# A change to a kernel

A Trainium2 kernel in raw Bass. Each change is traced through the code before it is run; then its result is given, and at the end why.

## The inputs

From the reference program:

~~~python
D_MODEL = 1024
BATCH = 1
SEQ = 512
DEPTH = 1
GRID_W = 64
F32 = jnp.float32
EPS = 1e-6
HY_WIDTH = D_MODEL // 4
NA_HEAD_DIM = 64
NA_WIDTH = D_MODEL // 2
NA_HEADS = NA_WIDTH // NA_HEAD_DIM
POOL_WIDTH = D_MODEL // 4
POOL_WINDOWS = (2, 4, 8, 16)
POOL_GROUPS = len(POOL_WINDOWS)
POOL_GROUP_DIM = POOL_WIDTH // POOL_GROUPS
IN_WIDTH = 3 * HY_WIDTH + 3 * NA_WIDTH + POOL_WIDTH
SHORT_CONV = 3
FILTER_EMB = 33
FILTER_BANDS = (FILTER_EMB - 1) // 2
FILTER_HIDDEN = 64
DECAY_FAST = 0.3
DECAY_SLOW = 1.5
DECAY_TARGET = 1e-2
NA_KH_MAX = 8
NA_KW = 16
N_EXPERTS = 16
EC_CAPACITY = 2
EXPERT_FF = 2 * D_MODEL
PLE_DIM = 256
GDN_HEADS = 4
GDN_DK = 128
GDN_DV = 128
CONV_WIDTH = 4
MLSTM_HEADS = 4
MLSTM_DQK = 64
MLSTM_DV = 128
CHUNK = 64
D_FF = -(-(8 * D_MODEL) // (3 * 256)) * 256
GDN_QK = GDN_HEADS * GDN_DK
GDN_V = GDN_HEADS * GDN_DV
ML_QK = MLSTM_HEADS * MLSTM_DQK
ML_V = MLSTM_HEADS * MLSTM_DV
CONV_CH = 2 * GDN_QK + GDN_V
NORM_EPS = 1e-6
def setup_inputs(seed=0):
    out = dict(first_inputs(seed))
    for name, value in second_inputs(seed + 1).items():
        if name != "x":
            out[name + "_2"] = value
    return out
def setup_inputs(seed=0):
    import zlib
    import numpy as np
    out = dict(_drawn_inputs(seed))
    spreads = {}
    factors = {'hy_short_b': 2.855,
     'hy_f_b1': 2.999,
     'hy_f_b2': 3.029,
     'hy_f_freq': 4.141,
     'na_rpb': 3.772,
     'mix_norm_g': 2.669,
     'norm2_g': 4.101,
     'gdn_norm_2': 4.219,
     'ml_i_bias_2': 200.0,
     'ml_norm_2': 3.859,
     'g_ple_2': 136.068,
     'g_ffn_2': 2.78}
    for name, (base, spread) in spreads.items():
        noise = np.random.default_rng([zlib.crc32(name.encode()), seed]).standard_normal(out[name].shape)
        drawn = base * np.exp(spread * noise) if base else spread * noise
        out[name] = __import__('jax').numpy.asarray(drawn.astype(out[name].dtype))
    for name, factor in factors.items():
        out[name] = (out[name] * factor).astype(out[name].dtype)
    return out
~~~

## The kernel

This version passes the check below. Parts that the changes do not touch are left out, as marked.

~~~python
from contextlib import ExitStack
import numpy as np
# ... lines 3 to 8 stand in the diff
P = 128
D = 1024
L = 512
NT = L // P
KD = D // P
EPS = 1e-6
HY, NAW, PW = D // 4, D // 2, D // 4
NH, HD = 8, 64
# ... lines 17 to 26 left out
NE, CAP, FF = 16, 64, 2048
# ... lines 28 to 31 left out
DFF = 2816
NFT = DFF // P
# ... lines 34 to 38 left out
R = 4
WCH = 2048
# ... lines 41 to 52 left out
C_UP = C_OUT2 + N_OUT2
C_DOWN = C_UP + N_UP
C_PLE = C_DOWN + N_DOWN
C_PG = C_PLE + N_PLE
N_CHUNKS = C_PG + N_PG
COLS = {}
def lay_columns():
# ... lines 60 to 66 stand in the diff
    return at
N_COLS = lay_columns()
ROW = {"gdn": (0, 128), "mln": (128, 512), "alog": (640, 4), "dtb": (644, 4), "ib": (648, 4), "fb": (652, 4)}
# ... lines 70 to 90 left out
        SHARED_AT[_name] = (_sem, _base)
        _base += _count
# ... lines 93 to 98 stand in the diff
        def S(name):
            sem = SHARED_AT[name][0] if name in SHARED_AT else name
            if sem not in named:
                named[sem] = ctx.enter_context(nc.semaphore(sem))
            return named[sem]
        def nth(name, n):
            return SHARED_AT[name][1] + n
        def view(start, *dims):
            n = int(np.prod(dims))
            v = arena[:, start:start + n]
            if len(dims) == 2:
                v = v.rearrange("p (a b) -> p a b", b=dims[1])
# ... lines 111 to 116 stand in the diff
        ones = view(8320, P)
        utri = view(8448, P)
# ... lines 119 to 121 left out
        grow = view(9600, D)
        stat = view(10624, 400)
        wring = [view(11024 + WCH * s, WCH) for s in range(R)]
        B = 11024 + WCH * R
        def col(name, i=0, p0=0, p1=P):
            c = COLS[name] + i
            return cols[p0:p1, c:c + 1]
# ... lines 129 to 131 left out
        def slot(c):
            return wring[c % R]
# ... lines 134 to 175 left out
        h2 = view(M0, NT, D)
        onehot = view(M0 + 4096, NT, NE * CAP)
# ... lines 178 to 189 left out
        rankc = view(M0 + 14016, NT, NE)
        iota = view(M0 + 14080, CAP)
        lg = view(M0 + 14144, NT, NE)
# ... lines 193 to 219 left out
        T0 = B + 20480
        def tmp(i, n=1):
            return view(T0 + 512 * i, 512 * n)
# ... lines 223 to 229 left out
            def wait(self, n=None):
                self.eng.wait_ge(S(self.name), self.n if n is None else n)
# ... lines 232 to 257 left out
        def wait_chunk(pe, c):
            pe.wait_ge(S(f"chunk_in{c % R}"), 16 * (c // R + 1))
        junk = view(T0 + 12288, D)
        blk = grow[:, 0:7 * P].rearrange("p (l c) -> p l c", c=P)
# ... lines 262 to 267 left out
        dec = tmp(21)
        dms = tmp(22)
        moff = [tmp(20), tmp(21)]
        xw = [tmp(22), tmp(23)]
        tin = view(B, 4, 512)
        tit = view(B + 2048, 4, 512)
        wneg = view(B + 8192, 4, 512)
# ... lines 275 to 280 stand in the diff
        expo = view(T0 + 2048, 1280)
        den = gsm[:, 16:32]
        oTa = view(B + 4096, 4, L)
# ... lines 284 to 289 stand in the diff
        nstat = [stat[:, 256 + 4 * i:260 + 4 * i] for i in range(5)]
        hstat = stat[:, 280:312]
        r_both = stat[:, 320:328]
        r13 = stat[:, 328:332]
        def norm_squares(act, norm, ready, step):
            for i in range(NT + 1):
                if i < NT:
                    act.wait_ge(S(ready), step(i))
                    if NT * norm + i:
                        act.wait_ge(S("norm_sq"), NT * norm + i)
                    act.activation(junk, x_res[:, i, :], ACT.Square, accum_out=nstat[norm][:, i:i + 1])\
                        .then_inc(S("norm_sq"), 1)
                if i:
                    act.wait_ge(S("norm_var"), NT * norm + i)
                    v = nstat[norm][:, i - 1:i]
                    act.activation(v, v, ACT.Sqrt).then_inc(S("norm_sd"), 1)
        def norm_var(dve, norm, i):
            dve.wait_ge(S("norm_sq"), NT * norm + i + 1)
            v = nstat[norm][:, i:i + 1]
            dve.tensor_scalar(v, v, 1.0 / D, EPS, ALU.mult, ALU.add).then_inc(S("norm_var"), 1)
        def norm_rstd(dve, own, norm, i):
            dve.wait_ge(S("norm_sd"), NT * norm + i + 1)
            v = nstat[norm][:, i:i + 1]
# ... lines 313 to 332 stand in the diff
                    norm_var(dve, norm, i)
                norm_rstd(dve, own, norm, i)
                dve.tensor_scalar(hn[:, i, :], x_res[:, i, :], nstat[norm][:, i:i + 1], None, ALU.mult)\
                    .then_inc(S("norm_scaled"), 1)
        def norm_turn_dve(dve, norm, gain):
            for k in range(1, KD, 2):
                dve.wait_ge(S("norm_turned"), KD * (norm - N3) + k + 1)
                dve.tensor_scalar(hT[:, k, :], bank[7][:, :], col(gain, k), None, ALU.mult).then_inc(S("norm_tv"), 1)
        def hv(v, h):
            return v[:, P * h:P * h + P]
        def second_pool(pool):
            pool.wait_ge(S("y_part"), NE * NFC)
# ... lines 345 to 352 stand in the diff
                    u = 4 * l + n
                    if u >= 2:
                        pool.wait_ge(S("x_filled" if u - 2 >= 4 else "t_made"), u - 2 - 3 if u - 2 >= 4 else u - 1)
                    pool.tensor_tensor(out=moff[n % 2].rearrange("p (h c) -> p h c", c=P),
                                       in0=maT[:, n, :].rearrange("p (h c) -> p h c", c=P),
                                       in1=blk[:, l, :].unsqueeze(1).to_broadcast([P, 4, P]), op=ALU.mult)\
                        .then_inc(S("moff_made"), 1)
        def second_pe(pe, mm, turn):
            norm_turn_pe(pe, turn, N3)
            pe.wait_ge(S("wg_in"), 16)
# ... lines 363 to 380 left out
            def aside(j):
                v, half = j // 2, j % 2
# ... lines 383 to 581 left out
            for c in range(N_OUT2 // 2):
# ... lines 583 to 585 left out
                for i in range(NT):
                    u = 4 * c + i
                    if u >= 4:
                        pe.wait_ge(S("out2_added"), u - 3)
                    for k in range(KD):
# ... lines 591 to 626 stand in the diff
            for u in range(8):
                i, n = u // 2, u % 2
                if u >= 4:
                    pe.wait_ge(S("pw_made"), u - 3)
                for k in range(2):
                    last = mm(bank[4 + u % 4][:, :], pT[:, k, P * i:P * i + P], w[:, k, 512 * n:512 * n + 512],
# ... lines 633 to 636 left out
            pe.wait_ge(S("down_added"), 8)
# ... lines 638 to 647 left out
        def second_dve(dve, own):
            stt = dve.scalar_tensor_tensor
            tt = dve.tensor_tensor
            ts = dve.tensor_scalar
            dve.wait_ge(S("gfirst_in"), 16)
            for i in range(NT):
                dve.wait_ge(S("first_sq"), i + 1)
                tt(out=x_res[:, i, :], in0=x_res[:, i, :], in1=grow, op=ALU.mult).then_inc(S("xg_made"), 1)
# ... lines 656 to 859 left out
            for c in range(N_OUT2 // 2):
                for i in range(NT):
                    dve.wait_ge(S("out2_filled"), 4 * c + i + 1)
                    xs = x_res[:, i, 512 * c:512 * c + 512]
                    tt(out=xs, in0=xs, in1=bank[4 + i][:, :], op=ALU.add).then_inc(S("out2_added"), 1)
# ... lines 865 to 888 stand in the diff
            for c in range(4):
                for i in range(NT):
                    u = 4 * c + i
                    dve.wait_ge(S("pg_copied"), u + 1)
                    g = tmp(u % 4)[:, 0:256]
                    own(tt(out=g, in0=g, in1=pw[:, i, 256 * c:256 * c + 256], op=ALU.mult))
                    own.wait()
                    xs = x_res[:, i, 256 * c:256 * c + 256]
# ... lines 897 to 903 stand in the diff
                norm_rstd(dve, own, NO, i)
                stt(out=hn[:, i, :], in0=x_res[:, i, :], scalar=nstat[NO][:, i:i + 1], in1=grow, op0=ALU.mult,
                    op1=ALU.mult).then_inc(S("out_made"), 1)
        def second_act(act, own):
            fn = act.activation
            for i in range(NT + 1):
                for which in range(2):
# ... lines 911 to 913 left out
                    if which == 0:
                        act.wait_ge(S("sc_added"), 8 * (NE - 1) + 2 * t + 4)
# ... lines 916 to 918 left out
                    if t:
                        act.wait_ge(S("norm_sq" if which else "first_sq"), t)
                    fn(sq, x_res[:, t, :], ACT.Square, accum_out=stat[:, 312 + 4 * which + t:313 + 4 * which + t])\
                        .then_inc(S("norm_sq" if which else "first_sq"), 1)
            act.wait_ge(S("norm_var"), NT)
# ... lines 924 to 926 left out
            for i in range(NT):
                act.wait_ge(S("norm_scaled"), i + 1)
                fn(x_res[:, i, :], x_res[:, i, :], ACT.Copy, scale=r_both[:, i:i + 1]).then_inc(S("x_first"), 1)
# ... lines 930 to 1025 left out
            for n in range(4):
                act.wait_ge(S("oa_filled"), n + 1)
                fn(oa[:, n, :], bank[n % 2][:, :], ACT.Copy).then_inc(S("oa_made"), 1)
# ... lines 1029 to 1031 left out
            fn(emcol.rearrange("p i h -> p (i h)"), bank[2][:, 16:32], ACT.Exp, scale=-1.0).then_inc(S("em_made"), 1)
# ... lines 1033 to 1043 left out
            def turned_out(u):
                act.wait_ge(S("oT_filled"), u + 1)
                fn((oTa, oTb)[u // 4][:, u % 4, :], bank[4 + u % 2][:, :], ACT.Copy).then_inc(S("oT_made"), 1)
            for h in range(MH):
                act.wait_ge(S("mx_made"), 4 * h + 4)
                fn(expo, expo, ACT.Exp, scale=-1.0).then_inc(S("me_made"), 1)
# ... lines 1050 to 1058 left out
            head_roots(1)
            for f in range(13, 16):
                gate_out(f)
# ... lines 1062 to 1077 stand in the diff
                i, n = u // 2, u % 2
                act.wait_ge(S("ple_filled"), u + 1)
                fn(pw[:, i, 512 * n:512 * n + 512], bank[4 + u % 4][:, :], ACT.Copy).then_inc(S("pw_made"), 1)
            norm_turn_act(act, N5, "gple")
            for c in range(4):
                for i in range(NT):
# ... lines 1084 to 1087 left out
                    fn(tmp(u % 4)[:, 0:256], bank[i][:, 0:256], ACT.Sigmoid).then_inc(S("pg_copied"), 1)
# ... lines 1089 to 1091 left out
        def _(sp):
            def chunk(c):
                if c >= R:
                    name, v = used[c - R]
                    sp.wait_ge(S(name), v)
                sp.dma_start(slot(c), wpack[c]).then_inc(S(f"chunk_in{c % R}"), 16)
            xT = A["xT"].rearrange("(k p) t -> p k t", p=P)
            sp.dma_start(hT[:, 0:4, :], xT[:, 0:4]).then_inc(S("xT_in0"), 16)
            sp.dma_start(view(8192, 3 * P + P), A["consts"]).then_inc(S("cols_in"), 16)
            sp.dma_start(hT[:, 4:8, :], xT[:, 4:8]).then_inc(S("xT_in1"), 16)
            sp.dma_start(cols[:, 0:N_COLS], A["cols"]).then_inc(S("cols_in"), 16)
# ... lines 1103 to 1108 left out
            sp.wait_ge(S("proj_filled"), 20)
            sp.dma_start(x_res, A["x"].rearrange("(i p) d -> p i d", p=P)).then_inc(S("x_in"), 16)
            for i in range(3):
                sp.wait_ge(S("proj_copied"), 16 + i + 2)
                sp.dma_start(vb_[0:64, i, :], va[64:P, i, :]).then_inc(S("vb_in"), 16)
                sp.dma_start(vb_[64:P, i, :], va[0:64, i + 1, :]).then_inc(S("vb_in"), 16)
# ... lines 1115 to 1119 left out
            def expert_chunk(e, c):
                s = 3 * (c % 2)
                sp.dma_start(mslot[s].rearrange("p (k n) -> p k n", n=FC), g_v[e, c]).then_inc(S(f"ew_in{s}"), 16)
                sp.dma_start(mslot[s + 1].rearrange("p (k n) -> p k n", n=FC), u_v[e, c]).then_inc(S(f"ew_in{s + 1}"), 16)
            def expert_down(e, c):
                s = 3 * (c % 2) + 2
                sp.dma_start(mslot[s].rearrange("p (k n) -> p k n", n=D), d_v[e, c]).then_inc(S(f"ew_in{s}"), 16)
            sp.wait_ge(S("out1_filled"), 8)
# ... lines 1128 to 1130 left out
            def refill(e, steps):
                for kind, c in steps:
                    if kind == "u":
                        sp.wait_ge(S("ab_filled"), e * NFC + (c + 1))
                        expert_chunk(e + (c + 2) // NFC, (c + 2) % NFC)
                    else:
                        sp.wait_ge(S("y_part"), e * NFC + (c + 1))
# ... lines 1138 to 1140 left out
            refill(NE - 1, (("u", 0), ("u", 1), ("d", 0), ("d", 1)))
            sp.wait_ge(S("y_part"), NE * NFC)
            sp.dma_start(wg, A["w_gates"].rearrange("(k p) n -> p k n", p=P)).then_inc(S("wg_in"), 16)
            for c in range(C_QKV, N_CHUNKS):
                if c >= C_QKV + R:
                    name, v = used[c - R]
# ... lines 1147 to 1154 stand in the diff
            sp.wait_ge(S("stored"), 16 * NT)
        @block.gpsimd
        def _(pool):
            own = Own(pool, "pool_own")
            pool.dma_start(pos, A["pos"]).then_inc(S("fnet_in"), 16)
            pool.dma_start(fw1, A["fw1"]).then_inc(S("fnet_in"), 16)
            pool.dma_start(fw2, A["fw2"]).then_inc(S("fnet_in"), 16)
            pool.dma_start(fwo, A["fwo"]).then_inc(S("fnet_in"), 16)
            pool.dma_start(decay[:, 0, :], A["deltas"].partition_broadcast(P)).then_inc(S("fnet_in"), 16)
            pool.dma_start(rows, A["rows"].partition_broadcast(P)).then_inc(S("rows_in"), 16)
            pool.dma_start(invc, A["invc"]).then_inc(S("rows_in"), 16)
            pool.dma_start(pwbd, A["pwbd"].rearrange("a p d -> p a d")).then_inc(S("rows_in"), 16)
            pool.memset(qz, 0.0).then_inc(S("qz_zero"), 1)
            mask = stat[:, 0:3 * KC].rearrange("p (a b) -> p a b", b=KC)
            pool.dma_start(mask, A["mask"]).then_inc(S("mask_in"), 16)
# ... lines 1170 to 1174 left out
            for a in range(3):
                w0 = 16 + KOFF[a]
                for h in range(NH):
# ... lines 1178 to 1180 left out
                    pool.tensor_tensor(out=dst, in0=src, in1=m, op=ALU.add).then_inc(S("bias_made"), 1)
# ... lines 1182 to 1187 left out
            pool.dma_start(cosm, A["cosm"].rearrange("(i p) k -> p i k", p=P)).then_inc(S("four_in"), 16)
            pool.dma_start(sinm, A["sinm"].rearrange("(i p) k -> p i k", p=P)).then_inc(S("four_in"), 16)
# ... lines 1190 to 1195 left out
            for m in range(2):
# ... lines 1197 to 1211 left out
                for p0, s in halves:
                    q = slice(p0, p0 + 64)
                    own(pool.tensor_tensor(out=pooled[q, m, :], in0=s[q, mid], in1=invc[q, m, :], op=ALU.mult))
                own.wait()
                pool.tensor_tensor(out=pooled[:, m, :], in0=pooled[:, m, :], in1=u[:, mid], op=ALU.subtract)\
# ... lines 1217 to 1225 stand in the diff
            oh = onehot.rearrange("p i (e s) -> p i e s", s=CAP)
            def weigh_choice(e):
                for half in range(2):
                    pool.tensor_tensor(out=pg[:, :, 64 * half:64 * half + 64],
                                       in0=oh[:, :, bass.ds(e, 1), :].rearrange("p i e s -> p i (e s)"),
# ... lines 1231 to 1236 stand in the diff
            second_pool(pool)
        @block.tensor
        def _(pe):
            mm = nc.tensor.matmul
            turn = nc.tensor.transpose
# ... lines 1242 to 1383 left out
            for c in range(N_OUT1 // 2):
# ... lines 1385 to 1387 left out
                for i in range(NT):
                    u = 4 * c + i
                    if u >= 4:
                        pe.wait_ge(S("out1_added"), u - 3)
# ... lines 1392 to 1407 stand in the diff
                              start=k == 0, stop=k == KD - 1)
            last.then_inc(S("lg_filled"), 1)
            pe.wait_ge(S("aff_made"), nth("aff_made", 1))
            for i in range(NT):
                last = turn(bank[7][0:NE, P * i:P * i + P], aff[:, i, :], ident)
            last.then_inc(S("aff_turned"), 1)
            pe.wait_ge(S("rank_made"), nth("rank_made", 1))
# ... lines 1415 to 1420 stand in the diff
                for k in range(KD):
                    for i in range(NT):
                        last = mm(bank[3][:, CAP * k:CAP * k + CAP], h2[:, i, P * k:P * k + P],
                                  onehot[:, i, bass.ds(e * CAP, CAP)], start=i == 0, stop=i == NT - 1)
# ... lines 1425 to 1431 left out
            def expert(e, first=False, final=False):
# ... lines 1433 to 1485 left out
                for i in range(NT):
                    last = turn(bank[6][:, P * i:P * i + P], pg[:, i, :], ident)
                last.then_inc(S("gt_filled"), 1)
                if not final:
# ... lines 1490 to 1495 stand in the diff
            expert(NE - 1, final=True)
            pe.wait_ge(S("gt_made"), NE)
            pe.wait_ge(S("y_copied"), NE * 2)
            scatter(NE, range(8))
            second_pe(pe, mm, turn)
# ... lines 1501 to 1513 left out
        def _(dve):
# ... lines 1515 to 1517 left out
            ts = dve.tensor_scalar
            for k in range(KD):
# ... lines 1520 to 1523 left out
                tt(out=hyt[:, k % 2, :], in0=hT[:, k, :], in1=hT[:, k, :], op=ALU.mult).then_inc(S("sq1_made"), 1)
            dve.wait_ge(S("sq1_summed"), KD)
            ts(hyt[:, 0, :], bank[0][:, :], 1.0 / D, EPS, ALU.mult, ALU.add).then_inc(S("var1_made"), 1)
# ... lines 1527 to 1596 left out
            def attend(n):
# ... lines 1598 to 1604 left out
                dve.tensor_reduce(out=sneg[:, 2 * n:2 * n + 2], in_=sc[n % 3].rearrange("p (h k) -> p h k", h=2),
                                  axis=AX.X, op=ALU.max, negate=True).then_inc(S("neg_made"), 1)
# ... lines 1607 to 1645 left out
            for j in range(NT):
                ts(ona[:, j, :], ona[:, j, :], nrs[:, j:j + 1], None, ALU.mult).then_inc(S("on_made"), 1)
            dve.wait_ge(S("x_in"), 16)
            for c in range(N_OUT1 // 2):
                for i in range(NT):
                    u = 4 * c + i
                    dve.wait_ge(S("out1_filled"), u + 1)
                    xs = x_res[:, i, 512 * c:512 * c + 512]
                    tt(out=xs, in0=xs, in1=bank[i][:, :], op=ALU.add).then_inc(S("out1_added"), 1)
            v2 = stat[:, 236:240]
            r2 = stat[:, 240:244]
            dve.wait_ge(S("n2sq_made"), nth("n2sq_made", NT))
            ts(v2, v2, 1.0 / D, EPS, ALU.mult, ALU.add).then_inc(S("n2var_made"), 1)
# ... lines 1659 to 1677 stand in the diff
            own(dve.reciprocal(rmx, rmx))
            own.wait()
            tt(out=aff, in0=lg, in1=rmx.unsqueeze(2).to_broadcast([P, NT, NE]), op=ALU.mult).then_inc(S("aff_made"), 1)
            dve.wait_ge(S("aff_turned"), nth("aff_turned", 1))
            w16 = work[0:NE, :]
            top = stat[0:NE, 248:256]
# ... lines 1684 to 1692 left out
            own(dve.tensor_tensor_scan(out=rank[0:NE, :], data0=sel[0:NE, :], data1=sel[0:NE, :], initial=0.0,
                                       op0=ALU.add, op1=ALU.bypass))
            own.wait()
            own(tt(out=rank[0:NE, :], in0=rank[0:NE, :], in1=sel[0:NE, :], op=ALU.mult))
            own.wait()
            ts(rank[0:NE, :], rank[0:NE, :], -1.0, None, ALU.add).then_inc(S("rank_made"), 1)
# ... lines 1699 to 1710 stand in the diff
                dve.wait_ge(S("silu_made"), e * NFC + (c + 1))
                dve.wait_ge(S("hid_turned"), e * NFC + (c + 1))
                tt(out=hid[c % 2], in0=silu[c % 2], in1=bank[c % 2][:, 256:512], op=ALU.mult).then_inc(S("h_made"), 1)
            def add_scattered(e, us):
                for u in us:
                    i, n = u // 2, u % 2
                    dve.wait_ge(S("sc_filled"), e * 8 + (u - 7))
                    xs = x_res[:, i, 512 * n:512 * n + 512]
                    tt(out=xs, in0=xs, in1=bank[6 + u % 2][:, :], op=ALU.add).then_inc(S("sc_added"), 1)
# ... lines 1720 to 1734 left out
        def _(act):
# ... lines 1736 to 1741 left out
            for i in (3, 2, 1, 0):
                fn(decay[:, i, :], decay[:, 0, :], ACT.Exp, scale=col("negt", i)).then_inc(S("decay_made"), 1)
            act.wait_ge(S("angle_made"), 1)
            fn(fh, fa, ACT.Sin).then_inc(S("fh_made"), 1)
            def proj_out(u):
# ... lines 1747 to 1752 left out
                elif u < 10:
# ... lines 1754 to 1756 left out
                    for hh in range(2):
                        q = slice(64 * hh, 64 * hh + 64)
                        last = fn(qz[q, 2 * m + hh, :].rearrange("p (c r) -> p r c", r=ROWS), grid[q], ACT.Copy,
                                  scale=HD ** -0.5)
# ... lines 1761 to 1805 left out
            for n in range(16):
# ... lines 1807 to 1811 left out
                fn(pt[n % 3], bank[n % 2][:, :], ACT.Copy).then_inc(S("pt_copied"), 1)
# ... lines 1813 to 1830 left out
            for i in range(NT):
                act.wait_ge(S("out1_added"), 5 + i)
                if i:
                    act.wait_ge(S("n2sq_made"), nth("n2sq_made", i))
                fn(sqd, x_res[:, i, :], ACT.Square, accum_out=v2[:, i:i + 1]).then_inc(S("n2sq_made"), 1)
            act.wait_ge(S("n2var_made"), nth("n2var_made", 1))
# ... lines 1837 to 1843 stand in the diff
                act.wait_ge(S("xs_filled"), e + 1)
                fn(xsT.rearrange("p k s -> p (k s)"), bank[3][:, :], ACT.Copy).then_inc(S("xs_made"), 1)
            def expert(e, final=False):
                def silu_of(c):
                    act.wait_ge(S("ab_filled"), e * NFC + (c + 1))
                    act.wait_ge(S("h_made"), e * NFC + (c + 1))
                    fn(silu[c % 2], bank[c % 2][:, 0:256], ACT.Silu).then_inc(S("silu_made"), 1)
                def turned(c):
                    act.wait_ge(S("hid_turned"), e * NFC + (c + 3))
                    fn(hidT[c % 2], bank[2][:, 256 * (c % 2):256 * (c % 2) + 256], ACT.Copy).then_inc(S("hidT_made"), 1)
# ... lines 1854 to 1862 left out
                fn(gt, bank[6][:, :], ACT.Copy).then_inc(S("gt_made"), 1)
# ... lines 1864 to 1866 left out
                fn(ysb[:, 0:512], bank[4][:, :], ACT.Copy).then_inc(S("y_copied"), 1)
# ... lines 1868 to 1872 left out
def tables():
# ... lines 1874 to 1899 left out
    blk = np.zeros((P, 7, P), f)
# ... lines 1901 to 1903 left out
    return dict(blk=blk, cosm=cosm, sinm=sinm, consts=consts.astype(f), invc=inv.reshape(P, 2 * L), mask=mask, pos=pos,
                deltas=deltas, wk=wk, negt=-t[:, 0], iota=np.arange(CAP, dtype=f))
def lay_out(a):
# ... lines 1907 to 1915 left out
    parts = [chunks(np.concatenate([hy, q, k, pu, v], 1), 256), chunks(a["w_out"][0], 256)]
# ... lines 1917 to 1933 left out
    def put(name, v):
        v = np.asarray(v).reshape(-1)
        if v.size < P:
            v = np.pad(v, (0, P - v.size))
        n = v.size // P
        cols[:, COLS[name]:COLS[name] + n] = v.reshape(n, P).T
    put("norm1", a["norm1_g"])
    for i in range(3):
        put(f"hw{i}", a["hy_short_w"][0, i])
    put("hb", a["hy_short_b"])
    put("skip", a["hy_skip"])
    put("pscale", a["pool_scale"])
    put("mixg", a["mix_norm_g"])
    put("gmix2", a["g_mix_2"])
# ... lines 1948 to 1953 stand in the diff
    put("freq", a["hy_f_freq"])
    put("wk", c["wk"])
    put("negt", c["negt"])
    put("alt2", 2.0 * (-1.0) ** np.arange(P))
# ... lines 1958 to 1989 left out
~~~

## The check

Each version is built for the chip and then run in the instruction-level simulator with its race detector on. The run must end, and the outputs must be finite and agree with the reference within bounds. A version can fail by a data race, a semaphore race, a deadlock, NaN or inf, wrong values, a read of memory that it has not written, or a refusal by the build. The simulator fills memory that was never written with NaN and refuses most reads of bytes that still belong to an earlier tile. The race detector takes semaphore waits and drains, with what follows from them, as order. Queue order serves between TensorE's matmuls and transposes, except in the row-tile case below; on another engine it does not order a compute instruction's write after an earlier compute instruction's read, whatever the distance. It also counts as data races, when nothing orders them, two engines on one PSUM bank and 32-partition quadrant, reads included; two matmuls from different row tiles of one tiling mode into one bank and quadrant; and two Pool instructions in which different Q7 cores both read or both write the same 16 partitions, the cores being counted from each operand's start partition. A wait on an engine's compute instruction covers its earlier compute instructions. Most reads of SBUF or PSUM bytes last written under another tensor's name are refused, padding included.

## Change 1, to the kernel above

~~~diff
--- before.py
+++ after.py
@@ -3,6 +3,7 @@
 import concourse.bass as bass
 from concourse import mybir
 F32 = mybir.dt.float32
+F32R = mybir.dt.float32r
 ACT = mybir.ActivationFunctionType
 ALU = mybir.AluOpType
 AX = mybir.AxisListType
@@ -60,7 +61,7 @@
     at = 0
     for name, n in (("norm1", 8), ("hw0", 6), ("hw1", 6), ("hw2", 6), ("hb", 6), ("skip", 2),
         ("pscale", 2), ("mixg", 8), ("gmix2", 8), ("cw0", 12), ("cw1", 12),
-                    ("cw2", 12), ("cw3", 12), ("gffn", 8), ("gple", 8), ("fb1", 1), ("fb2", 1),
+                    ("cw2", 12), ("cw3", 12), ("gffn", 8), ("gple", 8), ("norm2", 8), ("fb1", 1), ("fb2", 1),
                     ("freq", 1), ("wk", 4), ("negt", 4), ("alt2", 1)):
         COLS[name] = at
         at += n
@@ -93,6 +94,7 @@
 def program(nc, A, out):
     ctx = ExitStack()
     with ctx:
+        arena_at = -(-nc.sbuf_base // 32) * 32
         arena = ctx.enter_context(nc.sbuf_tensor("arena", [P, 53200], F32))
         bank = [ctx.enter_context(nc.psum_tensor(f"bank{i}", [P, 512], F32)) for i in range(8)]
         named = {}
@@ -111,6 +113,8 @@
             elif len(dims) == 3:
                 v = v.rearrange("p (a b c) -> p a b c", b=dims[1], c=dims[2])
             return v
+        def rounded(name, start, n):
+            return nc.alloc_sbuf_tensor_at(name, [P, n], F32R, offset=arena_at + 4 * start)[:, :]
         x_res = view(0, NT, D)
         hT = view(4096, KD, L)
         ident = view(8192, P)
@@ -275,6 +279,12 @@
         vnew = [tmp(20), tmp(21)]
         state = tmp(22)
         egl = gsm[:, 0:16]
+        hlo = [rounded(f"input_rest{k}", T0 + 512 * k, L) for k in range(KD)]
+        hhi = [rounded(f"input_rounded{k}", 4096 + 512 * k, L) for k in range(KD)]
+        wlo = [rounded(f"weight_rest{i}", 11024 + WCH * i, WCH) for i in range(R)]
+        whi = [rounded(f"weight_rounded{i}", T0 + 4096 + WCH * i, WCH) for i in range(R)]
+        ahi = [rounded(f"hidden_rounded{k}", B + 512 * k if k < 8 else B + 13312 + 512 * k, L) for k in range(NFT)]
+        fsilu = [view(B + 16384 + 512 * i, 512) for i in range(2)]
         brbank = [bank[3], bank[6], bank[0], bank[1]]
         sg = [view(T0 + 4096 + 512 * f, 512) for f in range(16)]
         brow, arow, mrow, mxrow = (view(T0 + 512 * i, L) for i in range(4))
@@ -284,6 +294,7 @@
         oTb = view(B + 6144, 4, L)
         mixed = view(B + 8192, KD, L)
         actT = view(B + 4096, NFT, L)
+        alo = [rounded(f"hidden_rest{k}", B + 4096 + 512 * k, L) for k in range(NFT)]
         pT = view(B + 15360, 2, L)
         pw = view(B + 4096, NT, D)
         N3, N4, N5, NO = range(4)
@@ -313,20 +324,31 @@
             own(dve.reciprocal(v, v))
             own.wait()
         def norm_turn_pe(pe, turn, norm):
-            half = KD // 2 * (norm - N3)
+            done = (0, KD // 2, KD // 2 + KD)[norm]
             pe.wait_ge(S("norm_scaled"), NT * (norm - N3) + NT)
             for k in range(KD):
-                if k >= 2:
-                    pe.wait_ge(S("norm_ta" if k % 2 == 0 else "norm_tv"), half + k // 2)
+                if k >= 2 and norm == N4:
+                    pe.wait_ge(S("norm_tv"), done + k - 1)
+                elif k >= 2:
+                    pe.wait_ge(S("norm_ta" if k % 2 == 0 else "norm_tv"), done + k // 2)
                 for i in range(NT):
                     last = turn(bank[6 + k % 2][:, P * i:P * i + P], hn[:, i, P * k:P * k + P], ident)
                 last.then_inc(S("norm_turned"), 1)
-            pe.wait_ge(S("norm_ta"), half + KD // 2)
-            pe.wait_ge(S("norm_tv"), half + KD // 2)
+            pe.wait_ge(S("norm_ta"), done + (KD if norm == N4 else KD // 2))
+            pe.wait_ge(S("norm_tv"), done + (KD if norm == N4 else KD // 2))
         def norm_turn_act(act, norm, gain):
             for k in range(0, KD, 2):
                 act.wait_ge(S("norm_turned"), KD * (norm - N3) + k + 1)
                 act.activation(hT[:, k, :], bank[6][:, :], ACT.Copy, scale=col(gain, k)).then_inc(S("norm_ta"), 1)
+        def split_turn_act(act, gain):
+            for k in range(KD):
+                act.wait_ge(S("norm_turned"), KD * (N4 - N3) + k + 1)
+                act.activation(hhi[k], bank[6 + k % 2][:, :], ACT.Copy, scale=col(gain, k)).then_inc(S("norm_ta"), 1)
+        def split_turn_dve(dve, gain):
+            for k in range(KD):
+                dve.wait_ge(S("norm_ta"), KD // 2 + k + 1)
+                dve.scalar_tensor_tensor(out=hlo[k], in0=bank[6 + k % 2][:, :], scalar=col(gain, k),
+                                         in1=hhi[k], op0=ALU.mult, op1=ALU.subtract).then_inc(S("norm_tv"), 1)
         def norm_scale(dve, own, norm):
             for i in range(NT):
                 if i == NT - 1:
@@ -345,8 +367,8 @@
             pool.memset(mqz, 0.0).then_inc(S("mq_zero"), 1)
             pool.memset(mv.rearrange("p i (h d) -> p (i h) d", d=129)[:, :, 128:129], 1.0).then_inc(S("mv_one"), 1)
             pool.wait_ge(S("xg_made"), NT)
-            pool.dma_start(blk, A["blk"]).then_inc(S("blk_in"), 16)
-            pool.wait_ge(S("blk_in"), 16)
+            pool.dma_start(blk, A["blk"]).then_inc(S("gfirst_in"), 16)
+            pool.wait_ge(S("gfirst_in"), 32)
             pool.wait_ge(S("prep_done"), 4)
             for l in range(7):
                 for n in range(4):
@@ -591,36 +613,44 @@
                         last = mm(bank[4 + i][:, :], mixed[:, k, P * i:P * i + P], w[:, :, k, :], start=k == 0, stop=k == KD - 1)
                     last.then_inc(S("out2_filled"), 1)
             norm_turn_pe(pe, turn, N4)
-            def up_tile(c, ic, f2, done):
+            def up_tile(c, parts, f2, done):
                 for which in range(2):
-                    pe.wait_ge(S(f"chunk_in{(c + which) % R}"), ic)
-                    w = slot(c + which).rearrange("p (k n) -> p k n", n=256)
+                    pe.wait_ge(S("wlo_made"), parts + which)
+                    wh = whi[(c + which) % R].rearrange("p (k n) -> p k n", n=256)
+                    wl = wlo[(c + which) % R].rearrange("p (k n) -> p k n", n=256)
+                    m = slice(P * f2, P * f2 + P)
                     if which == 0:
                         pe.wait_ge(S("act_made"), done)
                     for k in range(KD):
-                        last = mm(bank[2 * which + f2][:, :], w[:, k, P * f2:P * f2 + P], hT[:, k, :],
-                                  start=k == 0, stop=k == KD - 1)
+                        b = bank[2 * which + f2][:, :]
+                        mm(b, wl[:, k, m], hhi[k], start=k == 0, stop=False)
+                        mm(b, wh[:, k, m], hlo[k], start=False, stop=False)
+                        last = mm(b, wh[:, k, m], hhi[k], start=False, stop=k == KD - 1)
                     last.then_inc(S("up_filled"), 1)
             pe.sem_inc(S("act_made"), 2)
             with pe.Fori(0, NFT // 4) as r:
                 for q in range(4):
-                    c = C_UP + 2 * (q // 2)
-                    up_tile(c, r * 16 + 16 * (c // R + 1), q % 2, r * 4 + (q + 1))
+                    up_tile(C_UP + 2 * (q // 2), r * 4 + (2 * (q // 2) + 1), q % 2, r * 4 + (q + 1))
             for q in range(NFT % 4):
-                c = C_UP + NFT // 4 * 4
-                up_tile(c, 16 * (c // R + 1), q % 2, NFT // 4 * 4 + q + 1)
+                up_tile(C_UP + NFT // 4 * 4, NFT // 4 * 4 + 1, q % 2, NFT // 4 * 4 + q + 1)
             pe.wait_ge(S("act_made"), NFT + 2)
             for n in range(2):
                 for d in range(6):
                     c = C_DOWN + 6 * n + d
-                    wait_chunk(pe, c)
-                    w = slot(c).rearrange("p (k n) -> p k n", n=512)
-                    for k in range(4 * d, min(4 * d + 4, NFT)):
+                    ks = range(4 * d, min(4 * d + 4, NFT))
+                    pe.wait_ge(S("wlo_made"), NFT + 6 * n + d + 1)
+                    if n == 0:
+                        pe.wait_ge(S("alo_made"), ks[-1] + 1)
+                    wh = whi[c % R].rearrange("p (k n) -> p k n", n=512)
+                    wl = wlo[c % R].rearrange("p (k n) -> p k n", n=512)
+                    for k in ks:
                         for i in range(NT):
-                            last = mm(bank[4 * (1 - n) + i][:, :], actT[:, k, P * i:P * i + P], w[:, k - 4 * d, :],
-                                      start=k == 0, stop=k == NFT - 1)
+                            b, t = bank[4 * (1 - n) + i][:, :], slice(P * i, P * i + P)
+                            mm(b, alo[k][:, t], wh[:, k - 4 * d, :], start=k == 0, stop=False)
+                            mm(b, ahi[k][:, t], wl[:, k - 4 * d, :], start=False, stop=False)
+                            last = mm(b, ahi[k][:, t], wh[:, k - 4 * d, :], start=False, stop=k == NFT - 1)
                     last.then_inc(S("down_chunk"), 1)
-            pe.wait_ge(S("pT_in"), 16)
+            pe.wait_ge(S("wg_in"), 48)
             pe.wait_ge(S("down_added"), 4)
             wait_chunk(pe, C_PLE)
             w = slot(C_PLE).rearrange("p (k n) -> p k n", n=1024)
@@ -865,24 +895,55 @@
                     if c == 1 and i:
                         norm_var(dve, N4, i - 1)
             norm_scale(dve, own, N4)
-            norm_turn_dve(dve, N4, "gffn")
+            split_turn_dve(dve, "gffn")
+            def weight_rests(c, n):
+                for which in range(2):
+                    dve.wait_ge(S("whi_made"), n + which)
+                    w = slot(c + which)
+                    tt(out=wlo[(c + which) % R], in0=w, in1=whi[(c + which) % R], op=ALU.subtract)\
+                        .then_inc(S("wlo_made"), 1)
             def act_tile(f, f2, filled, silus):
                 dve.wait_ge(S("up_filled"), filled)
                 dve.wait_ge(S("fsilu_made"), silus)
-                tt(out=f, in0=tmp(f2), in1=bank[2 + f2][:, :], op=ALU.mult).then_inc(S("act_made"), 1)
+                tt(out=f, in0=fsilu[f2], in1=bank[2 + f2][:, :], op=ALU.mult).then_inc(S("act_made"), 1)
+            weight_rests(C_UP, 1)
             with dve.Fori(0, NFT // 4) as r:
                 for q in range(4):
+                    if q == 0:
+                        weight_rests(C_UP + 2, r * 4 + 3)
+                    if q == 2:
+                        weight_rests(C_UP, r * 4 + 5)
                     act_tile(actT[:, bass.ds(r * 4 + q, 1), :].rearrange("p a t -> p (a t)"), q % 2,
                              r * 8 + (2 * q + 2), r * 4 + (q + 1))
+            def down_rests(n, d):
+                j = 6 * n + d
+                if n == 0:
+                    for k in range(4 * d, min(4 * d + 4, NFT)):
+                        dve.wait_ge(S("ahi_made"), k + 1)
+                        tt(out=alo[k], in0=actT[:, k, :], in1=ahi[k], op=ALU.subtract)\
+                            .then_inc(S("alo_made"), 1)
+                dve.wait_ge(S("whi_made"), NFT + j + 1)
+                w = slot(C_DOWN + j)
+                tt(out=wlo[(C_DOWN + j) % R], in0=w, in1=whi[(C_DOWN + j) % R], op=ALU.subtract)\
+                    .then_inc(S("wlo_made"), 1)
+            def add_down(n, i):
+                xs = x_res[:, i, 512 * n:512 * n + 512]
+                tt(out=xs, in0=xs, in1=bank[4 * (1 - n) + i][:, :], op=ALU.add).then_inc(S("down_added"), 1)
+            down_rests(0, 0)
             for f in range(NFT // 4 * 4, NFT):
                 act_tile(actT[:, f, :], f % 2, 2 * f + 2, f + 1)
-            for n in range(2):
-                dve.wait_ge(S("down_chunk"), 6 * n + 6)
-                for i in range(NT):
-                    xs = x_res[:, i, 512 * n:512 * n + 512]
-                    tt(out=xs, in0=xs, in1=bank[4 * (1 - n) + i][:, :], op=ALU.add).then_inc(S("down_added"), 1)
-                    if n == 1 and i:
-                        norm_var(dve, N5, i - 1)
+            for j in range(1, 8):
+                down_rests(j // 6, j % 6)
+            dve.wait_ge(S("down_chunk"), 6)
+            for i in range(NT):
+                add_down(0, i)
+            for j in range(8, 12):
+                down_rests(j // 6, j % 6)
+            dve.wait_ge(S("down_chunk"), 12)
+            for i in range(NT):
+                add_down(1, i)
+                if i:
+                    norm_var(dve, N5, i - 1)
             norm_scale(dve, own, N5)
             norm_turn_dve(dve, N5, "gple")
             dve.wait_ge(S("pw_made"), 8)
@@ -897,7 +958,7 @@
                     tt(out=xs, in0=xs, in1=g, op=ALU.add).then_inc(S("pg_added"), 1)
                     if c == 3 and i:
                         norm_var(dve, NO, i - 1)
-            dve.wait_ge(S("gfin_in"), 16)
+            dve.wait_ge(S("wg_in"), 48)
             for i in range(NT):
                 if i == NT - 1:
                     norm_var(dve, NO, i)
@@ -1062,16 +1123,39 @@
             for u in range(4, 8):
                 turned_out(u)
             norm_squares(act, N4, "out2_added", lambda i: 5 + i)
-            norm_turn_act(act, N4, "gffn")
+            split_turn_act(act, "gffn")
+            def round_weights(c, loads):
+                for which in range(2):
+                    act.wait_ge(S(f"chunk_in{(c + which) % R}"), loads * 16)
+                    fn(whi[(c + which) % R], slot(c + which), ACT.Copy).then_inc(S("whi_made"), 1)
             def up_silu(f2, filled, made):
                 act.wait_ge(S("up_filled"), filled)
                 act.wait_ge(S("act_made"), made)
-                fn(tmp(f2), bank[f2][:, :], ACT.Silu).then_inc(S("fsilu_made"), 1)
+                fn(fsilu[f2], bank[f2][:, :], ACT.Silu).then_inc(S("fsilu_made"), 1)
+            round_weights(C_UP, C_UP // R + 1)
             with act.Fori(0, NFT // 4) as r:
                 for q in range(4):
+                    if q == 0:
+                        round_weights(C_UP + 2, r + ((C_UP + 2) // R + 1))
+                    if q == 2:
+                        round_weights(C_UP, r + (C_UP // R + 2))
                     up_silu(q % 2, r * 8 + (2 * q + 1), r * 4 + (q + 1))
+            def round_down(n, d):
+                j = 6 * n + d
+                if n == 0:
+                    for k in range(4 * d, min(4 * d + 4, NFT)):
+                        act.wait_ge(S("act_made"), k + 3)
+                        if k == 14:
+                            act.wait_ge(S("up_filled"), 2 * NFT)
+                        fn(ahi[k], actT[:, k, :], ACT.Copy).then_inc(S("ahi_made"), 1)
+                c = C_DOWN + j
+                act.wait_ge(S(f"chunk_in{c % R}"), 16 * (c // R + 1))
+                fn(whi[c % R], slot(c), ACT.Copy).then_inc(S("whi_made"), 1)
+            round_down(0, 0)
             for f in range(NFT // 4 * 4, NFT):
                 up_silu(f % 2, 2 * f + 1, f + 1)
+            for j in range(1, 12):
+                round_down(j // 6, j % 6)
             norm_squares(act, N5, "down_added", lambda i: 5 + i)
             act.wait_ge(S("down_chunk"), 12)
             for u in range(8):
@@ -1147,8 +1231,8 @@
                     sp.wait_ge(S(name), v)
                 sp.dma_start(slot(c), wpack[c]).then_inc(S(f"chunk_in{c % R}"), 16)
                 if c == C_DOWN:
-                    sp.dma_start(view(B + 15360, 2, L), A["pT"].rearrange("(k p) t -> p k t", p=P)).then_inc(S("pT_in"), 16)
-                    sp.dma_start(grow, A["gfin"].partition_broadcast(P)).then_inc(S("gfin_in"), 16)
+                    sp.dma_start(view(B + 15360, 2, L), A["pT"].rearrange("(k p) t -> p k t", p=P)).then_inc(S("wg_in"), 16)
+                    sp.dma_start(grow, A["gfin"].partition_broadcast(P)).then_inc(S("wg_in"), 16)
             for i in range(NT):
                 sp.wait_ge(S("out_made"), i + 1)
                 sp.dma_start(out.rearrange("a (i p) d -> i p (a d)", p=P)[i], hn[:, i, :]).then_inc(S("stored"), 16)
@@ -1217,9 +1301,9 @@
                     .then_inc(S("pooled_made"), 1)
             pool.wait_ge(S("pooled_made"), 2)
             pool.dma_start(grow, A["g2"].partition_broadcast(P)).then_inc(S("g2_in"), 16)
-            pool.wait_ge(S("out1_filled"), 8)
+            pool.wait_ge(S("s_made"), 16)
             pool.dma_start(wr, A["w_router"].rearrange("(k p) e -> p k e", p=P)).then_inc(S("wr_in"), 16)
-            pool.dma_start(iota, A["iota"].partition_broadcast(P)).then_inc(S("iota_in"), 16)
+            pool.dma_start(iota, A["iota"].partition_broadcast(P)).then_inc(S("wr_in"), 16)
             pool.wait_ge(S("h2_made"), NT)
             pool.dma_start(grow, A["gfirst"].partition_broadcast(P)).then_inc(S("gfirst_in"), 16)
             pool.wait_ge(S("onehot_made"), NT)
@@ -1231,6 +1315,7 @@
                                        in1=aff[:, :, bass.ds(e, 1)].to_broadcast([P, NT, CAP]), op=ALU.mult)\
                         .then_inc(S("pg_made"), 1)
             weigh_choice(0)
+            pool.wait_ge(S("onehot_made"), 2 * NT)
             with pool.Fori(1, NE) as e:
                 pool.wait_ge(S("gt_filled"), e)
                 weigh_choice(e)
@@ -1392,16 +1477,16 @@
                     for k in range(KD):
                         last = mm(bank[i][:, :], mixT[:, k, P * i:P * i + P], w[:, :, k, :], start=k == 0, stop=k == KD - 1)
                     last.then_inc(S("out1_filled"), 1)
-            pe.wait_ge(S("h2_made"), NT)
+            pe.wait_ge(S("out1_added"), 8)
             for k in range(KD):
                 if k >= 2:
                     pe.wait_ge(S("h2t_a" if k % 2 == 0 else "h2t_v"), k // 2)
                 for i in range(NT):
-                    last = turn(bank[4 + k % 2][:, P * i:P * i + P], h2[:, i, P * k:P * k + P], ident)
+                    last = turn(bank[4 + k % 2][:, P * i:P * i + P], x_res[:, i, P * k:P * k + P], ident)
                 last.then_inc(S("h2_turned"), 1)
             pe.wait_ge(S("h2t_a"), 4)
             pe.wait_ge(S("h2t_v"), 4)
-            pe.wait_ge(S("wr_in"), 16)
+            pe.wait_ge(S("wr_in"), 32)
             for i in range(NT):
                 for k in range(KD):
                     last = mm(bank[6][:, NE * i:NE * i + NE], hT[:, k, P * i:P * i + P], wr[:, k, :],
@@ -1415,6 +1500,7 @@
             for i in range(NT):
                 last = turn(bank[6][:, NE * i:NE * i + NE], rank[0:NE, P * i:P * i + P], ident[0:NE, 0:NE])
             last.then_inc(S("rank_turned"), 1)
+            pe.wait_ge(S("h2_made"), NT)
             pe.wait_ge(S("onehot_made"), NT)
             pe.sem_inc(S("hid_turned"), 2)
             def gather(e):
@@ -1490,6 +1576,7 @@
                     gather(e + 1)
                 down(3)
             gather(0)
+            pe.wait_ge(S("onehot_made"), 2 * NT)
             expert(0, first=True)
             with pe.Fori(1, NE - 1) as e:
                 expert(e)
@@ -1659,19 +1746,21 @@
             dve.wait_ge(S("n2sd_made"), nth("n2sd_made", 1))
             own(dve.reciprocal(r2, v2))
             own.wait()
+            for k in range(1, KD, 2):
+                dve.wait_ge(S("h2_turned"), nth("h2_turned", k + 1))
+                ts(hT[:, k, :], bank[5][:, :], col("norm2", k), None, ALU.mult).then_inc(S("h2t_v"), 1)
             dve.wait_ge(S("g2_in"), 16)
             for i in range(NT):
                 stt(out=h2[:, i, :], in0=x_res[:, i, :], scalar=r2[:, i:i + 1], in1=grow, op0=ALU.mult, op1=ALU.mult)\
                     .then_inc(S("h2_made"), 1)
-            for k in range(1, KD, 2):
-                dve.wait_ge(S("h2_turned"), nth("h2_turned", k + 1))
-                dve.tensor_copy(hT[:, k, :], bank[5][:, :]).then_inc(S("h2t_v"), 1)
             rmx = stat[:, 244:248]
             dve.wait_ge(S("lg_filled"), nth("lg_filled", 1))
             l3 = bank[6][:, 0:NT * NE].rearrange("p (i e) -> p i e", e=NE)
-            own(dve.tensor_reduce(out=rmx, in_=l3, axis=AX.X, op=ALU.max))
-            own.wait()
-            tt(out=lg, in0=l3, in1=rmx.unsqueeze(2).to_broadcast([P, NT, NE]), op=ALU.subtract).then_inc(S("lg_made"), 1)
+            own(tt(out=lg, in0=l3, in1=r2.unsqueeze(2).to_broadcast([P, NT, NE]), op=ALU.mult))
+            own.wait()
+            own(dve.tensor_reduce(out=rmx, in_=lg, axis=AX.X, op=ALU.max))
+            own.wait()
+            tt(out=lg, in0=lg, in1=rmx.unsqueeze(2).to_broadcast([P, NT, NE]), op=ALU.subtract).then_inc(S("lg_made"), 1)
             dve.wait_ge(S("lg_exp"), nth("lg_exp", 1))
             own(dve.tensor_reduce(out=rmx, in_=lg, axis=AX.X, op=ALU.add))
             own.wait()
@@ -1699,12 +1788,14 @@
             dve.wait_ge(S("rank_turned"), nth("rank_turned", 1))
             own(dve.tensor_copy(rankc, l3))
             own.wait()
-            dve.wait_ge(S("iota_in"), 16)
-            for i in range(NT):
-                tt(out=onehot[:, i, :].rearrange("p (e s) -> p e s", s=CAP),
-                   in0=iota.unsqueeze(1).to_broadcast([P, NE, CAP]),
-                   in1=rankc[:, i, :].unsqueeze(2).to_broadcast([P, NE, CAP]), op=ALU.is_equal)\
-                    .then_inc(S("onehot_made"), 1)
+            dve.wait_ge(S("wr_in"), 32)
+            for es in (slice(0, 2), slice(2, NE)):
+                for i in range(NT):
+                    n = es.stop - es.start
+                    tt(out=onehot[:, i, :].rearrange("p (e s) -> p e s", s=CAP)[:, es],
+                       in0=iota.unsqueeze(1).to_broadcast([P, n, CAP]),
+                       in1=rankc[:, i, es].unsqueeze(2).to_broadcast([P, n, CAP]), op=ALU.is_equal)\
+                        .then_inc(S("onehot_made"), 1)
             dve.sem_inc(S("h_made"), 2)
             dve.sem_inc(S("sc_added"), 2)
             def hidden(e, c):
@@ -1837,7 +1928,7 @@
             fn(v2, v2, ACT.Sqrt).then_inc(S("n2sd_made"), 1)
             for k in range(0, KD, 2):
                 act.wait_ge(S("h2_turned"), nth("h2_turned", k + 1))
-                fn(hT[:, k, :], bank[4][:, :], ACT.Copy).then_inc(S("h2t_a"), 1)
+                fn(hT[:, k, :], bank[4][:, :], ACT.Copy, scale=col("norm2", k)).then_inc(S("h2t_a"), 1)
             act.wait_ge(S("lg_made"), nth("lg_made", 1))
             fn(lg, lg, ACT.Exp).then_inc(S("lg_exp"), 1)
             def tokens(e):
@@ -1948,6 +2039,7 @@
     for i in range(4):
         put(f"cw{i}", a["conv_w_2"][0, i])
     put("gffn", a["g_ffn_2"])
+    put("norm2", a["norm2_g"])
     put("gple", a["g_ple_2"])
     put("fb1", a["hy_f_b1"])
     put("fb2", a["hy_f_b2"])
~~~

### Trace

1. Inventory in diff order.
   - `F32R`; column block `norm2` (8), so `N_COLS` goes 128 to 136; `arena_at` and `rounded` place F32R names over the arena.
   - New names `hlo`, `hhi`, `wlo`, `whi`, `ahi`, `alo`; plain view `fsilu`.
   - `norm_turn_pe` gets new counts; `split_turn_act` and `split_turn_dve` use banks 6 and 7.
   - `blk_in` folds into `gfirst_in`, `pT_in` and `gfin_in` into `wg_in`, `iota_in` into `wr_in`.
   - PE up and down become three F32R products, with `wlo_made` and `alo_made` waits.
   - DVE and ACT gain `weight_rests`, `down_rests`, `round_weights`, `round_down`.
   - Pool loads `wr` and `iota` after `s_made` 16.
   - The router transposes `x_res`, applies `norm2` on the copy, and multiplies the logits by `r2`.
   - `onehot` is made in two parts (8 increments).

2. Layout. B = 11024 + 8192 = 19216 and T0 = 39696. `hlo` is T0..T0+4096 and `whi` T0+4096..T0+12288, where `junk` starts; `junk` ends at 53008 of 53200. `hhi` covers `hT`; `wlo` covers the ring slots. `ahi` 0..7 is B..B+4096; 8..21 is B+17408..B+24576. `alo` covers `actT`, B+4096..B+15360; `pT` ends at B+16384 and `fsilu` at B+17408. The overlaps in time are slot/`wlo`, `actT`/`alo`, and `ahi[14..]`/`hlo`.

3. Bytes under the right name? `hhi` is written by ACT as itself and read by DVE and PE as itself; `hlo` likewise. A slot is DMA-written as arena, read as `slot` by ACT and DVE, then rewritten as `wlo` and read so by PE. `actT` is read as arena by `fn(ahi[k], actT[:, k, :]...)` and by the subtraction, then read only as `alo`. The `C_PLE` chunks, `hT` for N5 and `pw` are rewritten through arena views before use. No crossed read is printed.

4. `norm_turn_pe`. With N3, N4, N5 = 0, 1, 2, `done` is 0, 4, 12. In N4, k=2 waits `norm_tv` 5, the first rest, which frees bank 6; k=7 waits 10, the sixth rest, which frees bank 7. Can ACT and DVE meet in one bank? DVE waits `norm_ta` 4+k+1, after ACT's read of tile k; ACT then moves to the other bank, and reuse needs PE, which needs DVE. N4 ends at 12 and 12. N5 k=2 waits `norm_ta` 13, and its end is 16. The counts agree.

5. Up weights. NFT = 22, so 5 trips. ACT makes 2 before the loop and 4 per trip, 22 in all; DVE's waits are 1, 2, then r*4+3, +4, +5, +6. PE at r=0 waits 1,2 and then 3,4; at r=2, 9,10 and 11,12; in the tail 21,22. Loads at r=4, q=2: `r + C_UP//R + 2` is C_UP//R+6, which is chunk C_UP+20's load number.

6. Can ACT at q=2 wait for a chunk that needs ACT itself? C_UP+4 needs C_UP released, which tile 1 does; PE's tile 1 needs `act_made` 2, given by `pe.sem_inc(S("act_made"), 2)`, and weights 1,2. PE proceeds alone. At r=1, q=0, C_UP+6 needs tile 3, whose wait is `act_made` 4, two finished tiles. ACT and DVE have issued both. No cycle. The exact releases in `used` are in left-out lines, but `up_filled` is still incremented twice a tile.

7. Is `whi` overwritten under PE? ACT waits `chunk_in` of the next load, which follows PE's release of the slot; PE in turn waited for DVE's `wlo_made`. The in-place subtraction follows `whi_made`, so ACT's read of the slot is over. `fsilu[f2]` is rewritten at `act_made` f+1, meaning tile f-2 has been multiplied.

8. Down. ACT `round_down(0, 0)` waits `act_made` 3..6, tiles 0..3, all made inside the loop, and C_DOWN's chunk, which takes the slot of C_UP+18. DVE then runs `down_rests(0, 0)` with `ahi_made` 1..4 and `whi_made` 23 before tail tiles 20 and 21. PE's tail needs `act_made` 21 and 22 and weights 21, 22, all made earlier. Nothing waits backwards. At j=3, k=12..15, k=14 first waits `up_filled` 44, so PE's reads of `hlo` are over. That closes the T0 overlap.

9. Down order. PE n=0 needs weights 23..28 and `alo_made` up to 22; DVE makes those in j=1..5, then j=6,7, whose slots are freed by chunks 2 and 3 of n=0. `down_chunk` 6 then opens the adds and j=8..11. n=0 writes banks 4..7, n=1 banks 0..3, after `act_made` 24. Each bank has one group: `start=k == 0` only on its first product, `stop` on its last. Two F32R operands meet in every product, and the dropped rest×rest term is second order.

10. Merged semaphores. Could `wg_in` 16 be met by `pT` or `gfin`? They are issued after C_DOWN's release, which follows PE's first wait; the 48 waits need all three. `gfirst_in` 32 follows `xg_made`, itself after DVE's 16. `wr_in` is waited at 32 by both readers. As the Trainium skill says of DMA semaphores, only a full count shows that data has landed; all these waits take full totals.

11. Router. PE now waits `out1_added` 8 and transposes `x_res` into banks 4 and 5 while ACT squares `x_res`: only reads of it. ACT and DVE copy with `col("norm2", k)`; logits times `r2` equal the normalised product. `tt(out=lg, in0=l3, in1=r2...)` has one PSUM input, as the Trainium skill's PSUM page requires. Deadlock? DVE reaches the copies after `n2sd_made`, which needs only `out1_added`; none. `h2_made` still precedes `gather(0)`.

12. `h2_turned` now overlaps the n2 statistics. Its shared semaphore is assigned in left-out lines; if each group has one engine, PE's order keeps the count. The earlier load after `s_made` 16 and the width of `cols` for 136 columns also rest on left-out lines. The slice `cols[:, 0:N_COLS]` suggests room beyond N_COLS.

13. `onehot`: four increments for experts 0,1, then four. `gather(0)` and `weigh_choice(0)` use expert 0 after 4; both then wait 8 before anything else. Closed.

14. Weighing. No printed line fails. The riskiest new access is `ahi[14]` over `hlo`, closed by `act.wait_ge(S("up_filled"), 2 * NFT)`. What remains is the unseen semaphore grouping and the early `wr` load. The forecast is a pass.

Verdict before the run: it passes the check (chance of passing: 68 in 100).

### Result

The version passed the check.

## Why change 1 passed

A near version was refused by the build:

~~~text
AssertionError: SBUF tensor rounded_49 offset=16481 not aligned to 32
  line 2081, in kernel: program(nc, args, out)
  line 99, in program: rounded = nc.alloc_sbuf_tensor_at("rounded", [P, 53200], F32R, offset=arena_at)
~~~

From that version to this one (the hunks that bear on the fault; 4 others are left out):

~~~diff
--- before.py
+++ after.py
@@ -95,7 +95,6 @@
     ctx = ExitStack()
     with ctx:
-        arena_at = nc.sbuf_base
+        arena_at = -(-nc.sbuf_base // 32) * 32
         arena = ctx.enter_context(nc.sbuf_tensor("arena", [P, 53200], F32))
-        rounded = nc.alloc_sbuf_tensor_at("rounded", [P, 53200], F32R, offset=arena_at)
         bank = [ctx.enter_context(nc.psum_tensor(f"bank{i}", [P, 512], F32)) for i in range(8)]
         named = {}
@@ -115,7 +114,6 @@
                 v = v.rearrange("p (a b c) -> p a b c", b=dims[1], c=dims[2])
             return v
-        def round_view(start, *dims):
-            v = rounded[:, start:start + int(np.prod(dims))]
-            return v.rearrange("p (a b) -> p a b", b=dims[1]) if len(dims) == 2 else v
+        def rounded(name, start, n):
+            return nc.alloc_sbuf_tensor_at(name, [P, n], F32R, offset=arena_at + 4 * start)[:, :]
         x_res = view(0, NT, D)
         hT = view(4096, KD, L)
@@ -282,9 +280,9 @@
         state = tmp(22)
         egl = gsm[:, 0:16]
-        hlo = round_view(T0, KD, L)
-        hhi = round_view(4096, KD, L)
-        wlo = [round_view(11024 + WCH * i, WCH) for i in range(R)]
-        whi = [round_view(T0 + 4096 + WCH * i, WCH) for i in range(R)]
-        ahi = [round_view(B + 512 * k if k < 8 else B + 13312 + 512 * k, L) for k in range(NFT)]
+        hlo = [rounded(f"input_rest{k}", T0 + 512 * k, L) for k in range(KD)]
+        hhi = [rounded(f"input_rounded{k}", 4096 + 512 * k, L) for k in range(KD)]
+        wlo = [rounded(f"weight_rest{i}", 11024 + WCH * i, WCH) for i in range(R)]
+        whi = [rounded(f"weight_rounded{i}", T0 + 4096 + WCH * i, WCH) for i in range(R)]
+        ahi = [rounded(f"hidden_rounded{k}", B + 512 * k if k < 8 else B + 13312 + 512 * k, L) for k in range(NFT)]
         fsilu = [view(B + 16384 + 512 * i, 512) for i in range(2)]
         brbank = [bank[3], bank[6], bank[0], bank[1]]
@@ -297,5 +295,5 @@
         mixed = view(B + 8192, KD, L)
         actT = view(B + 4096, NFT, L)
-        alo = round_view(B + 4096, NFT, L)
+        alo = [rounded(f"hidden_rest{k}", B + 4096 + 512 * k, L) for k in range(NFT)]
         pT = view(B + 15360, 2, L)
         pw = view(B + 4096, NT, D)
~~~

The easiest place to break is the placing of the new F32R names by absolute byte offset. The message gives the deciding rule: an SBUF tensor's offset must be a multiple of 32. In the near version `arena_at = nc.sbuf_base` was 16481, which is 515 × 32 + 1, and `alloc_sbuf_tensor_at("rounded", ...)` passed it on unchanged. The build stopped there.

This version has `-(-nc.sbuf_base // 32) * 32`, which gives 16512 from that base. Each name then adds `4 * start`. The bases 4096, 11024, 19216 and 39696 are all multiples of 8 floats, and the strides of 512 and 2048 floats keep the 32-byte rule. The arena itself probably starts at the same rounded address; its placement is not printed. The Trainium skill's SBUF page asks only for element alignment, 4 bytes here. 16481 fails that too, and the builder's rule is stricter.

The near diff also replaces one arena-wide name by one name per piece. Whether an aligned single name would have passed was not run.

In time, the overlays hold by waits: `wlo` follows `whi_made`, `alo` follows `ahi_made`, and `ahi[14]` over `hlo` follows `act.wait_ge(S("up_filled"), 2 * NFT)`, that is, 44.

On a chip. No chip run of this version is shown, and a pass in the simulator leaves that open.

The trace in hindsight. The forecast was right. Steps 2, 3, 7 and 8 carried it: overlays, names and the waits for reuse. No step tests the byte alignment of `arena_at + 4 * start`, the fault of the near version; step 1 only lists `arena_at`.

Step 9, "DVE makes those in j=1..5", is false: weight 23 and `alo_made` 1 to 4 come from `down_rests(0, 0)`, so j=0..5. Step 10, "all these waits take full totals", is false: `wg_in` is also waited at 16 of 48 and `gfirst_in` at 16 of 32; those hold because the later loads are issued after these waits.

Steps 6, 7 and 12 rested partly on left-out lines. The pass settles, for the simulator, step 12's doubts about the shared semaphore, the early `wr` load and the width of `cols`.

To carry over. When a change places a second SBUF name over an existing buffer by absolute offset, work out base plus byte offset and check that it is a multiple of 32 for every name, before tracing the waits that order the overlay.
